# A change to a kernel

A Trainium2 kernel in Tile. Each change is traced through the code before it is run; then its result is given, and at the end why.

## The inputs

From the reference program:

~~~python
D_MODEL = 1024
BATCH = 1
SEQ = 512
DEPTH = 1
D_CONV = 512
CONV_GROUPS = 8
CONV_WIDTH = 3
HG_HEADS = 4
HG_KD = 128
HG_VD = 128
D_HG = HG_HEADS * HG_KD
D_MIX = D_CONV + D_HG
D_IN = 3 * D_CONV + 4 * D_HG
CHUNK = 32
PEER_HEADS = 8
N_KEYS = 128
N_EXPERTS = N_KEYS * N_KEYS
D_QUERY = 256
HALF_Q = D_QUERY // 2
PEER_TOPK = 16
TOKEN_BLOCK = 128
EPS = 1e-6
kernel_name = "hymba_conv_hgrn2_peer_block"
_drawn_inputs = setup_inputs
def setup_inputs(seed: int = 0) -> dict:
    key = jax.random.key(seed)
    ks = jax.random.split(key, 16)
    f32 = jnp.float32
    nrm = lambda k, shp: jax.random.normal(k, shp, f32)
    return {
        "x": nrm(ks[0], (BATCH, SEQ, D_MODEL)),
        "norm_mix": 1.0 + 0.02 * nrm(ks[1], (DEPTH, D_MODEL)),
        "w_in": nrm(ks[2], (DEPTH, D_MODEL, D_IN)) * D_MODEL ** -0.5,
        "conv_w": nrm(ks[3], (DEPTH, CONV_WIDTH, D_CONV)) * CONV_WIDTH ** -0.5,
        "conv_gain": 1.0 + 0.02 * nrm(ks[4], (DEPTH, D_CONV)),
        "hg_lb_logits": 0.1 * nrm(ks[5], (DEPTH + 1, D_HG)),
        "hg_gain": 1.0 + 0.02 * nrm(ks[6], (DEPTH, HG_VD)),
        "w_out": nrm(ks[7], (DEPTH, D_MIX, D_MODEL)) * D_MIX ** -0.5,
        "norm_ffn": 1.0 + 0.02 * nrm(ks[8], (DEPTH, D_MODEL)),
        "peer_wq": nrm(ks[9], (DEPTH, D_MODEL, PEER_HEADS * D_QUERY)) * D_MODEL ** -0.5,
        "peer_keys": nrm(ks[10], (DEPTH, PEER_HEADS, 2, N_KEYS, HALF_Q)) * HALF_Q ** -0.5,
        "peer_u": nrm(ks[11], (DEPTH, N_EXPERTS, D_MODEL)) * D_MODEL ** -0.5,
        "peer_v": nrm(ks[12], (DEPTH, N_EXPERTS, D_MODEL)) * PEER_HEADS ** -0.5,
        "norm_f": 1.0 + 0.02 * nrm(ks[13], (D_MODEL,)),
    }
def setup_inputs(seed=0):
    import zlib
    import numpy as np
    out = dict(_drawn_inputs(seed))
    spreads = {}
    factors = {'conv_gain': 8.456,
     'hg_lb_logits': 5.408,
     'hg_gain': 12.493,
     'norm_ffn': 8.644,
     'norm_f': 7.547}
    for name, (base, spread) in spreads.items():
        noise = np.random.default_rng([zlib.crc32(name.encode()), seed]).standard_normal(out[name].shape)
        drawn = base * np.exp(spread * noise) if base else spread * noise
        out[name] = __import__('jax').numpy.asarray(drawn.astype(out[name].dtype))
    for name, factor in factors.items():
        out[name] = (out[name] * factor).astype(out[name].dtype)
    return out
~~~

## The kernel

This version passes the check below.

~~~python
from contextlib import ExitStack
import numpy as np
import concourse.bacc as bacc
import concourse.bass as bass
import concourse.tile as tile
from concourse import mybir
from concourse.bass_utils import run_bass_kernel_spmd
F32 = mybir.dt.float32
F32R = mybir.dt.float32r
F16 = mybir.dt.float16
I32 = mybir.dt.int32
U32 = mybir.dt.uint32
AF = mybir.ActivationFunctionType
OP = mybir.AluOpType
AX = mybir.AxisListType
PSUM = bass.MemoryType.PSUM
DRAM = bass.MemoryType.DRAM
P = 128
T = 512
D = 1024
ND = D // P
NB = T // P
H = 8
NHP = 2 * H
K = 16
NK = 128
HG = 4
CH = 32
TD = T - P
EPS = 1e-6
QS = 128.0 ** -0.5
GSC = 2.0 ** 14
LOWEST = -3.4028234e38
SPILL = 64
LAG = 3
TAIL = 4
EARLY = 40
PACE = (2.2, 1.0)
E0POS = 0
OFFU = 16
OFFV = 16
GQ = 'scalar'
LQ = 'scalar'
STARTS = (16, 24, 29, 33, 36, 38, 40)
STEPS = (16, 8, 5, 4, 3, 2, 2)
NCAND = 50
OORD = (0, 2, 3, 1)
PRM = dict(norm_mix=0, conv_w=8, conv_gain=20, lb=24, hg_gain=32)
NPRM = 33
def body(ctx, tc, a):
    nc = tc.nc
    V, S, G, PE = nc.vector, nc.scalar, nc.gpsimd, nc.tensor
    def sb(name, bufs=1, **kw):
        return ctx.enter_context(tc.tile_pool(name=name, bufs=bufs, **kw))
    cst = sb("cst")
    hp = sb("hp")
    ws = sb("ws", 4)
    sm = sb("sm", 2)
    dr = sb("dr", space=DRAM)
    psA = sb("psA", 2, space=PSUM)
    def const(name, shape, dt=F32):
        return cst.tile(shape, dt, name=name)
    prm = const("prm", [P, NPRM])
    ident = const("ident", [P, P])
    maskc = const("maskc", [P, P], I32)
    gmask = const("gmask", [P, 2])
    scanm = const("scanm", [P, T])
    ones = const("ones", [P, 2])
    def gain(nm, j):
        return prm[:, PRM[nm] + j:PRM[nm] + j + 1]
    def rstd_of(ms, scale, n, tag="r"):
        v = sm.tile([P, n], F32, tag=tag + "a", name="va")
        V.tensor_scalar(v, ms, scale, EPS, op0=OP.mult, op1=OP.add)
        s = sm.tile([P, n], F32, tag=tag + "s", name="vs")
        S.activation(s, v, AF.Sqrt)
        r = sm.tile([P, n], F32, tag=tag + "r", name="vr")
        V.reciprocal(r, s)
        q = sm.tile([P, n], F32, tag=tag + "q", name="vq")
        V.tensor_mul(q, v, r)
        V.scalar_tensor_tensor(q, r, -0.5, q, op0=OP.mult, op1=OP.mult)
        o = sm.tile([P, n], F32, tag=tag + "o", name="vo")
        V.scalar_tensor_tensor(o, q, 1.5, r, op0=OP.add, op1=OP.mult)
        return o
    def split(src):
        hi = ws.tile([P, D], F32R, tag="hi", name="whi")
        S.activation(hi, src, AF.Copy)
        lo = ws.tile([P, D], F32R, tag="lo", name="wlo")
        V.tensor_sub(lo, src, hi.bitcast(F32))
        return hi, lo
    def wunit(src):
        raw = ring[0]()
        nc.sync.dma_start(out=raw, in_=src)
        return split(raw)
    ring = [None]
    def raw_ring(pool, bufs):
        ring[0] = lambda: pool.tile([P, D], F32, tag="raw", name="wraw", bufs=bufs)
    def mm3(out, l, r, first, last):
        PE.matmul(out, l[0], r[0], start=first, stop=False)
        PE.matmul(out, l[0], r[1], start=False, stop=False)
        PE.matmul(out, l[1], r[0], start=False, stop=last)
    hT = (hp.tile([P, ND, T], F32R, tag="hi", name="hThi"), hp.tile([P, ND, T], F32R, tag="lo", name="hTlo"))
    x1d = dr.tile([NB, P, D], F32, name="x1d")
    h2d = dr.tile([P, D], F32, name="h2d")
    Gd = dr.tile([NK // 4, P, TD // CH, 4, CH], F32, name="Gd")
    Ad = dr.tile([SPILL, P, TD], F32, name="Ad")
    mp = sb("mp", 2)
    front = ExitStack()
    psM = front.enter_context(tc.tile_pool(name="psM", bufs=6, space=PSUM))
    raw_ring(front.enter_context(tc.tile_pool(name="rf", bufs=1)), 4)
    fp = front.enter_context(tc.tile_pool(name="fp", bufs=1))
    ft = front.enter_context(tc.tile_pool(name="ft", bufs=7))
    def ps():
        return psM.tile([P, T], F32, tag="m", name="pm")
    def tmp(n=T):
        return ft.tile([P, T + 4], F32, tag="t", name="tmp")[:, :n]
    def big(tag, shape, dt=F32):
        return fp.tile(shape, dt, tag=tag, name=tag)
    xT = [big(t, [P, 2, T]) for t in ("F", "K", "G", "E1")]
    for t, nm in ((prm, "prm"), (ident, "ident")):
        S.dma_start(out=t, in_=a[nm])
    wraw = []
    for i in range(4):
        nc.sync.dma_start(out=xT[i], in_=a["xt"][:, 2 * i:2 * i + 2, :])
        wraw.append(ring[0]())
        nc.sync.dma_start(out=wraw[i], in_=a["w_in"][16 + i])
    G.memset(ones, 1.0)
    def make_h(dc):
        t = xT[dc // 2][:, dc % 2, :]
        S.activation(hT[0][:, dc, :], t, AF.Copy, scale=gain("norm_mix", dc))
        V.scalar_tensor_tensor(hT[1][:, dc, :], t, gain("norm_mix", dc), hT[0][:, dc, :].bitcast(F32), op0=OP.mult,
                               op1=OP.subtract)
    def proj_mm(o, w, dc):
        sl = slice(dc * P, (dc + 1) * P)
        mm3(o, (w[0][:, sl], w[1][:, sl]), (hT[0][:, dc, :], hT[1][:, dc, :]), dc == 0, dc == ND - 1)
    def proj(unit):
        w = wunit(a["w_in"][unit])
        o = ps()
        for dc in range(ND):
            proj_mm(o, w, dc)
        return o
    wf = []
    for i in range(4):
        make_h(2 * i)
        make_h(2 * i + 1)
        wf.append(split(wraw[i]))
    for t, nm in ((scanm, "scanm"), (maskc, "maskc"), (gmask, "gmask")):
        S.dma_start(out=t, in_=a[nm])
    pf = [ps() for h in range(HG)]
    for r in range(7):
        for h in range(HG):
            dd = r - h
            if 0 <= dd < 4:
                for dc in (2 * dd, 2 * dd + 1):
                    proj_mm(pf[h], wf[h], dc)
    acc = big("E2", [P, 2, T])
    sq = big("Q", [P, 2, T])
    for i in range(4):
        S.activation(sq if i else acc, xT[i], AF.Square)
        if i:
            V.tensor_add(acc, acc, sq)
    V.tensor_add(acc[:, 0, :], acc[:, 0, :], acc[:, 1, :])
    pm = psA.tile([P, T], F32, tag="a", name="pms")
    for tb in range(NB):
        PE.matmul(pm[:, 2 * tb:2 * tb + 2], acc[:, 0, tb * P:(tb + 1) * P], ones, start=True, stop=True)
    rs = rstd_of(pm[:, 0:2 * NB], 1.0 / D, 2 * NB)
    pr = psA.tile([P, T], F32, tag="a", name="prs")
    for tb in range(NB):
        PE.matmul(pr[:, tb * P:(tb + 1) * P], rs[:, 2 * tb:2 * tb + 1].to_broadcast([P, P]), ident, start=True, stop=True)
    rb = big("rb", [P, T])
    S.activation(rb, pr, AF.Copy)
    rb2 = big("rb2", [P, T])
    V.tensor_mul(rb2, rb, rb)
    lbe = sm.tile([P, HG], F32, name="lbe", bufs=1)
    l0, l1 = prm[:, PRM["lb"]:PRM["lb"] + HG], prm[:, PRM["lb"] + HG:PRM["lb"] + 2 * HG]
    lmx = sm.tile([P, HG], F32, name="lmx", bufs=1)
    V.tensor_max(lmx, l0, l1)
    e0 = sm.tile([P, HG], F32, name="e0", bufs=1)
    e1 = sm.tile([P, HG], F32, name="e1", bufs=1)
    V.tensor_sub(e0, l0, lmx)
    V.tensor_sub(e1, l1, lmx)
    S.activation(e0, e0, AF.Exp)
    S.activation(e1, e1, AF.Exp)
    V.tensor_add(e1, e0, e1)
    V.reciprocal(e1, e1)
    V.tensor_mul(lbe, e0, e1)
    lom = sm.tile([P, HG], F32, name="lom", bufs=1)
    V.tensor_scalar(lom, lbe, -1.0, 1.0, op0=OP.mult, op1=OP.add)
    tF, tQ = big("F", [P, HG, T]), big("Q", [P, HG, T])
    for h in range(HG):
        V.tensor_mul(tF[:, h, :], pf[h], rb)
        S.activation(tF[:, h, :], tF[:, h, :], AF.Sigmoid)
        V.tensor_scalar(tF[:, h, :], tF[:, h, :], lom[:, h:h + 1], lbe[:, h:h + 1], op0=OP.mult, op1=OP.add)
    for h in range(HG):
        o = proj(12 + h)
        t = tmp()
        V.tensor_mul(tQ[:, h, :], o, rb)
        S.activation(t, tQ[:, h, :], AF.Sigmoid)
        V.scalar_tensor_tensor(tQ[:, h, :], tQ[:, h, :], QS, t, op0=OP.mult, op1=OP.mult)
    v = big("v", [P, NB, HG * P])
    vw = [wunit(a["w_v"][i]) for i in range(3)]
    pv = [ps() for _ in range(NB)]
    for i in range(4):
        w = vw[i] if i < 3 else wunit(a["w_v"][i])
        for tb in range(NB):
            for k in range(2):
                dc = 2 * i + k
                mm3(pv[tb], (hT[0][:, dc, tb * P:(tb + 1) * P], hT[1][:, dc, tb * P:(tb + 1) * P]),
                    (w[0][:, k * T:(k + 1) * T], w[1][:, k * T:(k + 1) * T]), dc == 0, dc == ND - 1)
    for tb in range(NB):
        S.activation(v[:, tb, :], pv[tb], AF.Copy, scale=rs[:, 2 * tb:2 * tb + 1])
    gs = big("gs", [P, HG, T])
    for h in range(HG):
        o = proj(24 + h)
        t = tmp()
        V.tensor_mul(gs[:, h, :], o, rb)
        S.activation(t, gs[:, h, :], AF.Sigmoid)
        V.scalar_tensor_tensor(gs[:, h, :], gs[:, h, :], gain("hg_gain", 0), t, op0=OP.mult, op1=OP.mult)
    tK, tG = big("K", [P, HG, T]), big("G", [P, HG, T])
    tE1, tE2 = big("E1", [P, HG, T]), big("E2", [P, HG, T])
    dec = sm.tile([P, HG, NB * 4], F32, name="dec", bufs=1)
    for h in range(HG):
        V.tensor_scalar(tK[:, h, :], tF[:, h, :], -1.0, 1.0, op0=OP.mult, op1=OP.add)
        S.activation(tF[:, h, :], tF[:, h, :], AF.Ln)
        V.tensor_tensor_scan(tG[:, h, :], scanm, tF[:, h, :], 0.0, op0=OP.mult, op1=OP.add)
    for h in range(HG):
        g3 = tG[:, h, :].rearrange("p (n c) -> p n c", c=CH)
        S.activation(tE1[:, h, :], tG[:, h, :], AF.Exp)
        S.activation(tE2[:, h, :], tG[:, h, :], AF.Exp, scale=-1.0)
        V.tensor_sub(tF[:, h, :].rearrange("p (n c) -> p n c", c=CH),
                     g3[:, :, CH - 1:CH].to_broadcast([P, T // CH, CH]), g3)
        S.activation(tF[:, h, :], tF[:, h, :], AF.Exp)
        V.tensor_copy(dec[:, h, :], tE1[:, h, :].rearrange("p (n c) -> p n c", c=CH)[:, :, CH - 1])
        V.tensor_mul(tQ[:, h, :], tQ[:, h, :], tE1[:, h, :])
        V.tensor_mul(tE2[:, h, :], tE2[:, h, :], tK[:, h, :])
        V.tensor_mul(tF[:, h, :], tF[:, h, :], tK[:, h, :])
    keT = big("K", [P, NB, HG * P])
    At = big("G", [P, NB, HG, P])
    G.memset(At, 0.0)
    mixT = (big("mhi", [P, ND, T], F32R), big("mlo", [P, ND, T], F32R))
    Sst = [tmp().rearrange("p (h c) -> p h c", h=HG)]
    G.memset(Sst[0], 0.0)
    osn = big("E1", [P, NB, HG, P])
    def hgrn_pre(tb):
        o = ps()
        for h in range(HG):
            PE.transpose(o[:, h * P:(h + 1) * P], tF[:, h, tb * P:(tb + 1) * P], ident)
        S.activation(keT[:, tb, :], o, AF.Copy)
        o = ps()
        for h in range(HG):
            PE.matmul(o[:, h * P:(h + 1) * P], tE2[:, h, tb * P:(tb + 1) * P], tQ[:, h, tb * P:(tb + 1) * P],
                      start=True, stop=True)
        V.copy_predicated(At[:, tb, :, :], maskc[:, None, :].to_broadcast([P, HG, P]),
                          o.rearrange("p (h c) -> p h c", h=HG))
    def hgrn_state(tb):
        st = []
        new = big(("F", "E2")[tb % 2], [P, 4, HG, P])
        for j in range(4):
            n = 4 * tb + j
            st.append(Sst[0])
            if n == 4 * NB - 1:
                break
            u = ps()
            r = slice(j * CH, (j + 1) * CH)
            for h in range(HG):
                PE.matmul(u[:, h * P:(h + 1) * P], keT[r, tb, h * P:(h + 1) * P], v[r, tb, h * P:(h + 1) * P],
                          start=True, stop=True)
            s = new[:, j, :, :]
            if n == 0:
                S.activation(s.rearrange("p h c -> p (h c)"), u, AF.Copy)
            else:
                for h in range(HG):
                    V.scalar_tensor_tensor(s[:, h, :], Sst[0][:, h, :], dec[:, h, n:n + 1], u[:, h * P:(h + 1) * P],
                                           op0=OP.mult, op1=OP.add)
            Sst[0] = s
        return st
    def hgrn_out(tb, st):
        ms = sm.tile([P, HG], F32, tag="oms", name="oms")
        os_ = []
        for h in range(HG):
            o = psA.tile([P, T], F32, tag="a", name="po")[:, :P]
            PE.matmul(o, At[:, tb, h, :], v[:, tb, h * P:(h + 1) * P], start=True, stop=False)
            for j in range(4):
                PE.matmul(o[j * CH:(j + 1) * CH, :], tQ[:, h, tb * P + j * CH:tb * P + (j + 1) * CH],
                          st[j][:, h, :], start=False, stop=True, tile_position=(0, j * CH))
            os_.append(osn[:, tb, h, :])
            S.activation(os_[h], o, AF.Copy)
            S.activation(tmp(P), os_[h], AF.Square, accum_out=ms[:, h:h + 1])
        r = rstd_of(ms, 1.0 / P, HG, "o")
        for h in range(HG):
            V.tensor_scalar(os_[h], os_[h], r[:, h:h + 1], None, op0=OP.mult)
        return os_
    def hgrn_mix(tb, os_):
        pt = ps()
        for h in range(HG):
            PE.transpose(pt[:, h * P:(h + 1) * P], os_[h], ident)
        cs = slice(tb * P, (tb + 1) * P)
        t = tmp()
        t3 = t.rearrange("p (h c) -> p h c", h=HG)
        V.tensor_mul(t3, pt.rearrange("p (h c) -> p h c", h=HG), gs[:, :, cs])
        S.activation(mixT[0][:, 4:8, cs], t3, AF.Copy)
        V.tensor_sub(mixT[1][:, 4:8, cs], t3, mixT[0][:, 4:8, cs].bitcast(F32))
    def conv_c(fc):
        pc = proj(fc)
        c = tmp()
        V.tensor_mul(c, pc, rb2)
        return c
    def conv_h(fc, c):
        ph = proj(4 + fc)
        u = tmp(T + 4)
        G.memset(u[:, 0:4], 0.0)
        V.tensor_mul(u[:, 4:], c, ph)
        y = tmp()
        cw = [gain("conv_w", 4 * j + fc) for j in range(3)]
        V.tensor_scalar(y, u[:, 2:T + 2], cw[0], None, op0=OP.mult)
        V.scalar_tensor_tensor(y, u[:, 3:T + 3], cw[1], y, op0=OP.mult, op1=OP.add)
        V.scalar_tensor_tensor(y, u[:, 4:T + 4], cw[2], y, op0=OP.mult, op1=OP.add)
        V.tensor_mul(y, y, rb)
        return y
    def conv_b(fc, y):
        pb = proj(8 + fc)
        yb = tmp()
        V.tensor_mul(yb, pb, y)
        sq = tmp()
        S.activation(sq, yb, AF.Square)
        return yb, sq
    def conv_norm(yb, sq):
        pm = psA.tile([P, T], F32, tag="a", name="pc")
        for tb in range(NB):
            PE.matmul(pm[:, 2 * tb:2 * tb + 2], sq[:, tb * P:(tb + 1) * P], gmask, start=True, stop=True)
        r = rstd_of(pm[:, :2 * NB], 1.0 / 64, 2 * NB, "c")
        rx = tmp()
        S.activation(rx.rearrange("p (g c) -> p g c", c=64), r.unsqueeze(2).to_broadcast([P, 2 * NB, 64]), AF.Copy)
        return yb, rx
    def conv_mix(fc, yb, rx):
        pr = psA.tile([P, T], F32, tag="a", name="pc")
        for tb in range(NB):
            PE.matmul(pr[:, tb * P:(tb + 1) * P], rx[:, tb * P:(tb + 1) * P], ident, start=True, stop=True)
        t = tmp()
        V.scalar_tensor_tensor(t, yb, gain("conv_gain", fc), pr, op0=OP.mult, op1=OP.mult)
        S.activation(mixT[0][:, fc, :], t, AF.Copy)
        V.tensor_sub(mixT[1][:, fc, :], t, mixT[0][:, fc, :].bitcast(F32))
    late = None
    c = conv_c(0)
    for tb in range(NB):
        hgrn_pre(tb)
    for tb in range(NB):
        st = hgrn_state(tb)
        if late:
            late = (tb - 1,) + conv_norm(*late)
        y = conv_h(tb, c)
        os_ = hgrn_out(tb, st)
        if late:
            conv_mix(*late)
        late = conv_b(tb, y)
        if tb < NB - 1:
            c = conv_c(tb + 1)
            hgrn_mix(tb, os_)
    nfb = fp.tile([P, D], F32, tag="v", name="nfb")
    nc.sync.dma_start(out=nfb, in_=a["norm_ffn"].to_broadcast([P, D]))
    x1 = [big(t, [P, 2, D]) for t in ("F", "K")]
    for tb in range(NB):
        S.dma_start(out=x1[tb // 2][:, tb % 2, :], in_=a["x"][tb * P:(tb + 1) * P, :])
    po = [ps() for _ in range(NB)]
    def out_mm(w, i, tb):
        for k in range(2):
            dc = 2 * i + k
            mm3(po[tb], (mixT[0][:, dc, tb * P:(tb + 1) * P], mixT[1][:, dc, tb * P:(tb + 1) * P]),
                (w[0][:, k * T:(k + 1) * T], w[1][:, k * T:(k + 1) * T]), i == 0 and k == 0, i == OORD[-1] and k == 1)
    def res(tb, hf):
        return x1[tb // 2][:, tb % 2, hf * T:(hf + 1) * T]
    wo = {i: wunit(a["w_out"][0, i]) for i in OORD}
    for tb in range(NB):
        out_mm(wo[0], 0, tb)
    late = (NB - 1,) + conv_norm(*late)
    for tb in range(NB - 1):
        out_mm(wo[2], 2, tb)
    hgrn_mix(NB - 1, os_)
    conv_mix(*late)
    for i, tbs in ((3, (0, 1, 2, 3)), (2, (3,)), (1, (0, 1, 2, 3))):
        for tb in tbs:
            out_mm(wo[i], i, tb)
    ms = sm.tile([P, 2, NB], F32, tag="ms2", name="ms2")
    for tb in range(NB):
        V.tensor_add(res(tb, 0), res(tb, 0), po[tb])
        S.activation(tmp(), res(tb, 0), AF.Square, accum_out=ms[:, 0, tb:tb + 1])
    po = [ps() for _ in range(NB)]
    wo = {i: wunit(a["w_out"][1, i]) for i in OORD}
    def uchunk(c):
        w = wunit(a["u_l"][c])
        o = psA.tile([P, T], F32, tag="a", name="pa")[:, :TD]
        for dc in range(ND):
            sl = slice(dc * P, (dc + 1) * P)
            mm3(o, (w[0][:, sl], w[1][:, sl]), (h2T[0][:, dc, P:], h2T[1][:, dc, P:]), dc == 0, dc == ND - 1)
        gl = mp.tile([P, TD], F32, tag="gl", name="gl", bufs=LAG + 1)
        S.activation(gl, o, AF.Gelu)
        if c < SPILL:
            G.dma_start(out=Ad[c], in_=gl)
        return gl
    h2T = (hp.tile([P, ND, T], F32R, tag="hi", name="h2Thi"), hp.tile([P, ND, T], F32R, tag="lo", name="h2Tlo"))
    h2s = [fp.tile([P, D], F32, tag=t, name="h2s") for t in ("gs", "Q", "G", "E1")]
    def ffn_norm(tb):
        V.tensor_add(res(tb, 1), res(tb, 1), po[tb])
        S.activation(tmp(), res(tb, 1), AF.Square, accum_out=ms[:, 1, tb:tb + 1])
        m = sm.tile([P, 1], F32, tag="m1", name="m1")
        V.tensor_add(m, ms[:, 0, tb:tb + 1], ms[:, 1, tb:tb + 1])
        r = rstd_of(m, 1.0 / D, 1)
        nc.sync.dma_start(out=x1d[tb], in_=x1[tb // 2][:, tb % 2, :])
        for hf in range(2):
            V.scalar_tensor_tensor(h2s[tb][:, hf * T:(hf + 1) * T], res(tb, hf), r, nfb[:, hf * T:(hf + 1) * T],
                                   op0=OP.mult, op1=OP.mult)
    def ffn_t(tb):
        for hf in range(2):
            pt = ps()
            for j in range(4):
                PE.transpose(pt[:, j * P:(j + 1) * P], h2s[tb][:, (4 * hf + j) * P:(4 * hf + j + 1) * P], ident)
            d3 = (slice(None), slice(4 * hf, 4 * hf + 4), slice(tb * P, (tb + 1) * P))
            p3 = pt.rearrange("p (j c) -> p j c", j=4)
            S.activation(h2T[0][d3], p3, AF.Copy)
            V.tensor_sub(h2T[1][d3], p3, h2T[0][d3].bitcast(F32))
    seq = (1, 2, 3, 0)
    for n, tb in enumerate(seq):
        for i in OORD:
            out_mm(wo[i], i, tb)
        ffn_norm(tb)
        if n >= 2:
            ffn_t(seq[n - 2])
    ffn_t(seq[2])
    nc.sync.dma_start(out=h2d, in_=h2s[0])
    uchunk(0)
    ffn_t(seq[3])
    wq0 = [wunit(a["wq"][i]) for i in range(2)]
    front.close()
    kp = sb("kp")
    e_i32 = kp.tile([P, H * K], I32, name="e_i32")
    gate0 = kp.tile([P, H * K], F32, name="gate0")
    act0 = kp.tile([P, H * K], F32, name="act0")
    w0 = kp.tile([P, H * K], F32, name="w0")
    h2n = kp.tile([P, D], F32, name="h2n")
    y0 = kp.tile([P, D], F32, name="y0")
    S.dma_start(out=h2n, in_=h2d)
    G.memset(y0, 0.0)
    sel = ExitStack()
    psS = sel.enter_context(tc.tile_pool(name="psS", bufs=6, space=PSUM))
    raw_ring(sel.enter_context(tc.tile_pool(name="rs", bufs=1)), 8)
    sp = sel.enter_context(tc.tile_pool(name="sp", bufs=1))
    s2 = sel.enter_context(tc.tile_pool(name="s2", bufs=2))
    def ps():
        return psS.tile([P, T], F32, tag="m", name="pm")
    keys = sp.tile([P, NHP, NK], F32, name="keys")
    S.dma_start(out=keys, in_=a["keys"])
    iota4 = sp.tile([P, NK, 4], F16, name="iota4")
    S.dma_start(out=iota4, in_=a["iota4"])
    iota16 = sp.tile([P, K], F16, name="iota16")
    S.dma_start(out=iota16, in_=a["iota16"])
    topv = [sp.tile([P, H, 2, K], F32, name="tv%d" % tb) for tb in range(NB)]
    topi = [sp.tile([P, H, 2, K], U32, name="ti%d" % tb) for tb in range(NB)]
    def top16(src, n, vout, iout):
        V.max(vout[:, 0:8], src)
        V.max_index(iout[:, 0:8], vout[:, 0:8], src)
        r = s2.tile([P, n], F32, tag="mr%d" % n, name="mr")
        V.match_replace(r, vout[:, 0:8], src, LOWEST)
        V.max(vout[:, 8:16], r)
        V.max_index(iout[:, 8:16], vout[:, 8:16], r)
    def query(i):
        w = wq0[i] if i < 2 else wunit(a["wq"][i])
        o = ps()
        for dc in range(ND):
            sl = slice(dc * P, (dc + 1) * P)
            mm3(o, (w[0][:, sl], w[1][:, sl]), (h2T[0][:, dc, :], h2T[1][:, dc, :]), dc == 0, dc == ND - 1)
        q = s2.tile([P, T], F32, tag="A", name="q")
        S.activation(q, o, AF.Copy)
        return q
    def scores(i, q):
        o = ps()
        for tb in range(NB):
            PE.matmul(o[:, tb * NK:(tb + 1) * NK], q[:, tb * P:(tb + 1) * P], keys[:, i, :], start=True, stop=True)
        s = s2.tile([P, NB, NK], F32, tag="B1", name="s")
        S.activation(s.rearrange("p a b -> p (a b)"), o, AF.Copy)
        for tb in (1, 2, 3, 0):
            top16(s[:, tb, :], NK, topv[tb][:, i // 2, i % 2, :], topi[tb][:, i // 2, i % 2, :])
    def pick(tbs):
        n = len(tbs) * H
        cf = sp.tile([P, len(tbs), H, K], F16, tag="cf", name="cf")
        gs = []
        for j, tb in enumerate(tbs):
            v1, v2 = topv[tb][:, :, 0, :], topv[tb][:, :, 1, :]
            cand = s2.tile([P, H, NCAND], F32, tag="B2", name="cand")
            for a0, st, m in ((0, 0, 16), (1, 16, 8), (2, 24, 5), (3, 29, 4), (4, 33, 3)):
                V.tensor_add(cand[:, :, st:st + m], v2[:, :, 0:m], v1[:, :, a0:a0 + 1].to_broadcast([P, H, m]))
            V.tensor_add(cand[:, :, 36:42].rearrange("p h (x y) -> p h x y", y=2),
                         v1[:, :, 5:8].unsqueeze(3).to_broadcast([P, H, 3, 2]),
                         v2[:, :, 0:2].unsqueeze(2).to_broadcast([P, H, 3, 2]))
            V.tensor_add(cand[:, :, 42:50], v1[:, :, 8:16], v2[:, :, 0:1].to_broadcast([P, H, 8]))
            cv = s2.tile([P, H, K], F32, tag="cv", name="cv")
            ci = s2.tile([P, H, K], U32, tag="ci", name="ci")
            for h in range(H):
                top16(cand[:, h, :], NCAND, cv[:, h, :], ci[:, h, :])
            g = sp.tile([P, H, K], F32, tag="g%d" % j, name="g")
            V.tensor_sub(g, cv, cv[:, :, 0:1].to_broadcast([P, H, K]))
            S.activation(g, g, AF.Exp)
            gsum = sp.tile([P, H], F32, tag="gsum", name="gsum")
            V.tensor_reduce(gsum, g, axis=AX.X, op=OP.add)
            V.reciprocal(gsum, gsum)
            V.tensor_mul(g, g, gsum.unsqueeze(2).to_broadcast([P, H, K]))
            gs.append(g.rearrange("p h k -> p (h k)"))
            V.tensor_copy(cf[:, j, :, :], ci)
        cf = cf.rearrange("p j h k -> p (j h k)")
        pa = sp.tile([P, n * K], F16, tag="pa", name="pa")
        pb = sp.tile([P, n * K], F16, tag="pb", name="pb")
        for j, (st, stp) in enumerate(zip(STARTS, STEPS)):
            m2 = s2.tile([P, n * K], F16, tag="B1", name="m2")
            if j:
                m = s2.tile([P, n * K], F16, tag="A", name="m")
                V.tensor_scalar(m, cf, float(st), None, op0=OP.is_ge)
                V.tensor_add(pa, pa, m)
            else:
                V.tensor_scalar(pa, cf, float(st), None, op0=OP.is_ge)
            V.tensor_scalar(m2, cf, float(st), float(stp), op0=OP.is_ge, op1=OP.mult)
            V.tensor_sub(pb, pb if j else cf, m2)
        V.scalar_tensor_tensor(pa, cf, -34.0, pa, op0=OP.add, op1=OP.max)
        V.scalar_tensor_tensor(pb, cf, 42.0, pb, op0=OP.is_lt, op1=OP.mult)
        return pa, pb, gs
    def lookup(tb, j, picked):
        pa, pb, gs = picked
        idx = []
        for p_, pos in ((0, pa), (1, pb)):
            pos = pos[:, j * H * K:(j + 1) * H * K]
            ti = s2.tile([P, H, K], F16, tag="tif", name="tif")
            V.tensor_copy(ti, topi[tb][:, :, p_, :])
            oh = sp.tile([P, H * K, K], F16, tag="oh", name="oh")
            V.tensor_tensor(oh, pos.unsqueeze(2).to_broadcast([P, H * K, K]),
                            iota16[:, None, :].to_broadcast([P, H * K, K]), OP.is_equal)
            oh4 = oh.rearrange("p (h k) j -> p h k j", h=H)
            V.tensor_mul(oh4, oh4, ti.unsqueeze(2).to_broadcast([P, H, K, K]))
            V.tensor_add(oh[:, :, 0:8], oh[:, :, 0:8], oh[:, :, 8:16])
            V.tensor_add(oh[:, :, 0:4], oh[:, :, 0:4], oh[:, :, 4:8])
            V.tensor_add(oh[:, :, 0:2], oh[:, :, 0:2], oh[:, :, 2:4])
            ix = sp.tile([P, H * K], F32, tag="ix%d" % p_, name="ix")
            V.tensor_add(ix, oh[:, :, 0], oh[:, :, 1])
            idx.append(ix)
        return idx[0], idx[1], gs[j]
    def experts0():
        i1, i2, g = lookup(0, 0, pick((0,)))
        V.scalar_tensor_tensor(e_i32, i1, float(NK), i2, op0=OP.mult, op1=OP.add)
        V.tensor_copy(gate0, g)
    gt = {}
    picked = []
    def pick_dense():
        picked.append(pick((1, 2, 3)))
    def gate_t(tb):
        i1, i2, g = lookup(tb, tb - 1, picked[0])
        o = ps()
        for j, t in enumerate((i1, i2, g)):
            PE.transpose(o[:, j * P:(j + 1) * P], t, ident)
        r = s2.tile([P, 4, P], F16, tag="gt", name="gt")
        S.activation(r[:, 0:2, :].rearrange("p a b -> p (a b)"), o[:, 0:2 * P], AF.Copy)
        S.activation(r[:, 2, :], o[:, 2 * P:3 * P], AF.Copy, scale=GSC)
        V.scalar_tensor_tensor(r[:, 3, :], o[:, 2 * P:3 * P], GSC, r[:, 2, :], op0=OP.mult, op1=OP.subtract)
        gt[tb] = r
    stg = {}
    def gate_m(tb, b):
        r = gt[tb]
        def view(j):
            return r[:, j, b * 16:(b + 1) * 16].rearrange("p (q t) -> p q t", t=4).unsqueeze(2).to_broadcast(
                [P, 4, NK, 4])
        io = iota4[:, None, :, :].to_broadcast([P, 4, NK, 4])
        A = s2.tile([P, 4, NK, 4], F16, tag="A", name="A")
        B1 = s2.tile([P, 4, NK, 4], F16, tag="B1", name="B1")
        B2 = s2.tile([P, 4, NK, 4], F16, tag="B2", name="B2")
        V.tensor_tensor(A, io, view(0), OP.is_equal)
        V.tensor_tensor(B1, io, view(1), OP.is_equal)
        V.tensor_mul(B2, B1, view(3))
        V.tensor_mul(B1, B1, view(2))
        if b % 2 == 0:
            stg[0] = s2.tile([P, NK // 4, 4, CH], F32, tag="stg", name="stg")
        st = stg[0].rearrange("p g c t -> p t (g c)")
        for q in range(4):
            o = ps()
            o3 = o.rearrange("p (t i) -> p t i", t=4)
            for t in range(4):
                PE.matmul(o3[:, t, :], A[:, q, :, t], B2[:, q, :, t], start=True, stop=False)
                PE.matmul(o3[:, t, :], A[:, q, :, t], B1[:, q, :, t], start=False, stop=True)
            t0 = (b % 2) * 16 + q * 4
            S.activation(st[:, t0:t0 + 4, :], o3, AF.Copy, scale=1.0 / GSC)
        if b % 2 == 1:
            blk = (tb - 1) * 4 + b // 2
            G.dma_start(out=Gd[:, :, blk].rearrange("g p c t -> p g (c t)"),
                        in_=stg[0].rearrange("p g c t -> p g (c t)"))
    prev = None
    for i in range(NHP):
        q = query(i)
        if i:
            scores(i - 1, prev)
        prev = q
    scores(NHP - 1, prev)
    def rows(tab, j):
        t = ring[0]()
        G.indirect_dma_start(out=t, out_offset=None, in_=a[tab],
                             in_offset=bass.IndirectOffsetOnAxis(ap=e_i32[:, j:j + 1], axis=0))
        return t
    def gu(j):
        r = rows("u", j)
        if j % 16 < OFFU:
            V.tensor_mul(r, r, h2n)
            S.activation(r, r, AF.Copy, accum_out=act0[:, j:j + 1])
        else:
            V.scalar_tensor_tensor(r, r, 1.0, h2n, op0=OP.mult, op1=OP.mult, accum_out=act0[:, j:j + 1])
        if j % 16 == 15:
            s = slice(j - 15, j + 1)
            S.activation(w0[:, s], act0[:, s], AF.Gelu)
            V.tensor_mul(w0[:, s], w0[:, s], gate0[:, s])
    def gv(j):
        r = rows("v", j)
        if j % 16 < OFFV:
            S.activation(r, r, AF.Copy, scale=w0[:, j:j + 1])
            V.tensor_add(y0, y0, r)
        else:
            V.scalar_tensor_tensor(y0, r, w0[:, j:j + 1], y0, op0=OP.mult, op1=OP.add)
    slots = [(gu, j) for j in range(16)]
    for b in range(1, 8):
        for j in range(16):
            slots += [(gu, 16 * b + j), (gv, 16 * b - 16 + j)]
    slots += [(gv, 112 + j) for j in range(16)]
    slots = slots[::-1]
    def take(n):
        for _ in range(n):
            if slots:
                f, j = slots.pop()
                f(j)
    work = [(30.0, pick_dense, ())]
    if E0POS == 0:
        work = [(14.0, experts0, ())] + work
    for tb in (1, 2, 3):
        work.append((8.0, gate_t, (tb,)))
        for b in range(8):
            work.append((4.6, gate_m, (tb, b)))
        if E0POS == tb:
            work.append((14.0, experts0, ()))
    total = sum(w[0] for w in work)
    done, nu, ng = 0.0, 1, 0
    for cost, f, args in work:
        f(*args)
        done += cost
        while nu < SPILL and nu < SPILL * done / total:
            uchunk(nu)
            nu += 1
        while f is gate_m and ng < EARLY * done / total:
            take(1)
            ng += 1
    gls = {}
    for k in range(LAG):
        gls[SPILL + k] = uchunk(SPILL + k)
    sel.close()
    psY = sb("psY", 1, space=PSUM)
    raw_ring(sb("rm", 1), 12)
    vp = sb("vp", 2)
    yp = [[psY.tile([P, T], F32, name="y%d%d" % (tb, hf)) for hf in range(2)] for tb in range(3)]
    Gt = {}
    def gload(g):
        Gt[g] = vp.tile([P, TD // CH, 4, CH], F32, tag="G", name="Gt", bufs=3)
        getattr(nc, GQ).dma_start(out=Gt[g].rearrange("p b c t -> p (b c t)"), in_=Gd[g].rearrange("p b c t -> p (b c t)"))
    def vchunk(c, gl):
        if gl is None:
            gl = vp.tile([P, TD], F32, tag="glr", name="glr", bufs=4)
            getattr(nc, LQ).dma_start(out=gl, in_=Ad[c])
        vh, vl = wunit(a["v_l"][c])
        w = vp.tile([P, TD], F32, tag="w", name="w", bufs=4)
        V.tensor_mul(w.rearrange("p (b t) -> p b t", t=CH), gl.rearrange("p (b t) -> p b t", t=CH),
                     Gt[c // 4][:, :, c % 4, :])
        wh = vp.tile([P, TD], F32R, tag="wh", name="wh", bufs=4)
        S.activation(wh, w, AF.Copy)
        wl = vp.tile([P, TD], F32R, tag="wl", name="wl", bufs=4)
        V.tensor_sub(wl, w, wh.bitcast(F32))
        return wh, wl, vh, vl
    def vmm(ops, tb, first, last):
        wh, wl, vh, vl = ops
        ts_ = slice(tb * P, (tb + 1) * P)
        for hf in range(2):
            cs = slice(hf * T, (hf + 1) * T)
            mm3(yp[tb][hf], (wh[:, ts_], wl[:, ts_]), (vh[:, cs], vl[:, cs]), first, last)
    order = list(range(SPILL, NK)) + list(range(SPILL))
    gload(order[0] // 4)
    gload(order[0] // 4 + 1)
    acc_ = 0.0
    tail = []
    for n, c in enumerate(order):
        if n % 4 == 0 and n // 4 + 2 < NK // 4:
            gload(order[n + 8] // 4)
        if SPILL + n + LAG < NK:
            gls[SPILL + n + LAG] = uchunk(SPILL + n + LAG)
            acc_ += PACE[0]
        else:
            acc_ += PACE[1]
        ops = vchunk(c, gls.pop(c, None))
        if n < NK - TAIL:
            for tb in range(3):
                vmm(ops, tb, n == 0, False)
        else:
            tail.append(ops)
        k = int(acc_)
        acc_ -= k
        take(k)
    take(len(slots))
    nfb = vp.tile([P, D], F32, name="nfb", bufs=1)
    S.dma_start(out=nfb, in_=a["norm_f"].to_broadcast([P, D]))
    def finish(tb, ys):
        xx = vp.tile([P, D], F32, tag="xx", name="xx")
        S.dma_start(out=xx, in_=x1d[tb])
        ms = sm.tile([P, 2], F32, tag="fms", name="fms")
        jk = vp.tile([P, D], F32, tag="jk", name="jk", bufs=2)
        for hf in range(2):
            cs = slice(hf * T, (hf + 1) * T)
            V.tensor_add(xx[:, cs], xx[:, cs], ys[hf])
            S.activation(jk[:, cs], xx[:, cs], AF.Square, accum_out=ms[:, hf:hf + 1])
        m = sm.tile([P, 1], F32, tag="m1", name="m1")
        V.tensor_add(m, ms[:, 0:1], ms[:, 1:2])
        r = rstd_of(m, 1.0 / D, 1, "f")
        for hf in range(2):
            cs = slice(hf * T, (hf + 1) * T)
            V.scalar_tensor_tensor(xx[:, cs], xx[:, cs], r[:, 0:1], nfb[:, cs], op0=OP.mult, op1=OP.mult)
            nc.sync.dma_start(out=a["out"][tb * P:(tb + 1) * P, cs], in_=xx[:, cs])
    finish(0, [y0[:, 0:T], y0[:, T:]])
    for tb in range(3):
        for n, ops in enumerate(tail):
            vmm(ops, tb, False, n == TAIL - 1)
        finish(tb + 1, yp[tb])
def kernel(x, norm_mix, w_in, conv_w, conv_gain, hg_lb_logits, hg_gain, w_out, norm_ffn, peer_wq, peer_keys,
           peer_u, peer_v, norm_f):
    c = np.ascontiguousarray
    x, norm_mix, w_in, conv_w, conv_gain, hg_lb_logits, hg_gain, w_out, norm_ffn, peer_wq, peer_keys, peer_u, \
        peer_v, norm_f = (np.asarray(t) for t in (
            x, norm_mix, w_in, conv_w, conv_gain, hg_lb_logits, hg_gain, w_out, norm_ffn, peer_wq, peer_keys,
            peer_u, peer_v, norm_f))
    w = w_in[0]
    def cols(m, n):
        return c(m.reshape(ND, P, n, P).transpose(2, 1, 0, 3).reshape(n, P, D))
    def wide(m):
        return c(m.reshape(4, 2, P, T).transpose(0, 2, 1, 3).reshape(4, P, D))
    pos = np.arange(P)
    prm = np.concatenate([norm_mix[0].reshape(8, P), conv_w[0].reshape(12, P), conv_gain[0].reshape(4, P),
                          hg_lb_logits.reshape(8, P), hg_gain[0].reshape(1, P)], axis=0).T
    ins = dict(
        x=c(x[0]),
        xt=c(x[0].T.reshape(ND, P, T).transpose(1, 0, 2)),
        prm=c(prm),
        w_in=cols(w, 28),
        w_v=wide(w[:, 2560:3072]),
        w_out=c(np.stack([wide(w_out[0][:, :T]), wide(w_out[0][:, T:])])),
        wq=cols(peer_wq[0], 16),
        keys=c(peer_keys[0].reshape(NHP, NK, P).transpose(2, 0, 1)),
        u=c(peer_u[0]),
        v=c(peer_v[0]),
        u_l=c(peer_u[0].reshape(NK, NK, ND, P).transpose(1, 3, 2, 0).reshape(NK, P, D)),
        v_l=c(peer_v[0].reshape(NK, NK, D).transpose(1, 0, 2)),
        norm_ffn=c(norm_ffn[0].reshape(1, D)),
        norm_f=c(norm_f.reshape(1, D)),
        ident=np.eye(P, dtype=np.float32),
        maskc=c(((pos[:, None] <= pos[None, :]) & (pos[:, None] // CH == pos[None, :] // CH)).astype(np.int32)),
        gmask=c((pos[:, None] // 64 == np.arange(2)[None, :]).astype(np.float32)),
        scanm=c(np.broadcast_to((np.arange(T) % CH != 0).astype(np.float32), (P, T))),
        iota4=c(np.broadcast_to(pos[None, :, None], (P, P, 4)).astype(np.float16)),
        iota16=c(np.broadcast_to(np.arange(K)[None, :], (P, K)).astype(np.float16)),
    )
    nc = bacc.Bacc("TRN2", target_bir_lowering=False, num_devices=1)
    a = {n: nc.dram_tensor("in_%s_dram" % n, t.shape, mybir.dt.from_np(t.dtype), kind="ExternalInput").ap()
         for n, t in ins.items()}
    a["out"] = nc.dram_tensor("out_0_dram", (T, D), F32, kind="ExternalOutput").ap()
    with tile.TileContext(nc, schedule_with_timeline_sim=True) as tc, ExitStack() as ctx:
        body(ctx, tc, a)
    r = run_bass_kernel_spmd(nc, [{"in_%s_dram" % n: t for n, t in ins.items()}], core_ids=[0])
    return r.results[0]["out_0_dram"].reshape(1, T, D)
~~~

## The check

Each version is built for the chip and then run in the instruction-level simulator with its race detector on. The run must end, and the outputs must be finite and agree with the reference within bounds. A version can fail by a data race, a semaphore race, a deadlock, NaN or inf, wrong values, a read of memory that it has not written, or a refusal by the build. The simulator fills memory that was never written with NaN and refuses most reads of bytes that still belong to an earlier tile. Tile gives a tile its slot at its first write; tiles of one tag take their slots in the order in which the code first writes them, while other ready work may be reordered; a deadlock over slots is found when the kernel is built.

## Change 1, to the kernel above

~~~diff
--- before.py
+++ after.py
@@ -31,15 +31,15 @@
 QS = 128.0 ** -0.5
 GSC = 2.0 ** 14
 LOWEST = -3.4028234e38
-SPILL = 64
+SPILL = 72
 LAG = 3
 TAIL = 4
-EARLY = 40
-PACE = (2.2, 1.0)
-E0POS = 0
-OFFU = 16
-OFFV = 16
-GQ = 'scalar'
+EARLY = 30
+PACE = (2.65, 1.1)
+E0POS = 3
+OFFU = 0
+OFFV = 0
+GQ = 'gpsimd'
 LQ = 'scalar'
 STARTS = (16, 24, 29, 33, 36, 38, 40)
 STEPS = (16, 8, 5, 4, 3, 2, 2)
~~~

### Trace

1. The diff has one hunk, all of it module constants. `SPILL` 64 to 72 alters the shape of `Ad`, the `uchunk` loop bound, `order` and `gls`. `EARLY` 40 to 30 alters how many slots `take(1)` pops inside the selection phase. `PACE` alters how many slots each main-loop trip takes. `E0POS` 0 to 3 alters where `experts0` stands in `work`, which touches `e_i32` and `gate0`. `OFFU` and `OFFV` 16 to 0 choose the branches in `gu` and `gv` (tag "raw", `act0`, `y0`). `GQ` scalar to gpsimd moves the loads of `Gt` (tag "G", 3 slots).

2. `SPILL`: `Ad = dr.tile([SPILL, P, TD], ...)` grows to 72 rows in DRAM, and `if c < SPILL` writes rows 0 to 71. `order` is 72..127 followed by 0..71, still 128 entries. `order[0] // 4` is 18 and 72 divides by 4, so each group of four chunks shares one `Gt` entry. At n=0, groups 18 and 19 are loaded and `order[8] // 4` is 20. At n=56, c=0, and group 0 was loaded at n=48. The last load is n=116 with `order[124]`=68, group 17. No index leaves the list.

3. Does `gls` still fit its 4 slots? Before the main loop `uchunk` runs for 72, 73 and 74. At n=0 it runs for 75 and `vchunk` pops 72, so four are live. At n=52, 72+52+3=127 is the last; at n=53 the test fails. From n=56, `gls.pop(c, None)` gives None and `Ad[c]` is read, with c from 0 to 71, all spilled. Does the spill loop reach 72? At the end done equals total up to floating rounding, and `nu < SPILL * done / total` admits nu=71 even if the quotient falls slightly under 72. This closes.

4. `GQ`: `getattr(nc, GQ).dma_start(out=Gt[g]..., in_=Gd[g]...)` becomes a load from the GpSimd queue. Both sides are F32, so neither cast nor transpose is involved. `Gd` is written by `G.dma_start(out=Gd[:, :, blk]...)` from the same queue. The Trainium skill's page "DMA: Bandwidth & Descriptors" says two DMAs through one queue are not ordered, so a completion wait is needed. `Gd` is a tile of pool `dr`, and Tile tracks its write and read and places that wait. Tag "G" has three slots; at n=4 the fourth group takes the slot of the first, whose last reader, the `V.tensor_mul` for n=3, is already issued.

5. `OFFU` = 0: `j % 16 < 0` is never true, so each `gu` runs `V.scalar_tensor_tensor(r, r, 1.0, h2n, ..., accum_out=act0[:, j:j + 1])`. Both inputs are SBUF fp32 tiles starting at partition 0, and the output exactly overlays the first input. `OFFV` = 0: `V.scalar_tensor_tensor(y0, r, w0[:, j:j + 1], y0, ...)` is a chain through `y0`, which `G.memset(y0, 0.0)` wrote. These operands are legal for VectorE. Dropping the ScalarE forms removes no writer of any tile that is read later.

6. `PACE`: trips n=0..52 add 2.65 each, 140.45; the remaining 75 add 1.1 each, 82.5. About 222 are taken. There are 256 slots, about 30 go early, and `take(len(slots))` drains what is left. Every `gu` and `gv` is issued once.

7. `E0POS` with `EARLY`. The printed work list is now `[(30.0, pick_dense, ())]`, then for tb=1: `gate_t`, eight `gate_m`; the same for tb=2 and tb=3; then, because `E0POS == tb` at tb=3, `(14.0, experts0, ())`. `experts0` is the last entry. Total is 30 + 3*(8 + 36.8) + 14 = 178.4.

8. Do any slots get taken before that last entry? The line is `while f is gate_m and ng < EARLY * done / total: take(1)`. Nothing in it tests whether `experts0` has run. First `gate_m`, tb=1, b=0: done = 42.6, 30*42.6/178.4 = 7.16, so eight takes. A middle one, tb=2, b=3: done = 30+44.8+8+18.4 = 101.2, quotient 17.02, so ng reaches 18. The last `gate_m`, tb=3, b=7: done = 164.4, quotient 27.6, so ng = 28. All 28 pops precede `experts0`.

9. What do those pops read? `slots[::-1]` with `pop()` yields `gu(0)` first. It calls `rows("u", 0)`, whose `G.indirect_dma_start` takes `ap=e_i32[:, 0:1]`. Who wrote `e_i32` by then? The only writer is `V.scalar_tensor_tensor(e_i32, i1, float(NK), i2, ...)` in `experts0`. The tile comes from `kp`, made after `front.close()`, and nothing presets it. Tile derives dependencies from the order of the code, so the later write cannot become the producer of the earlier read; it is ordered after it as a write after read. The gather uses indices that were never produced.

10. The same holds for `gate0`: `gu(15)` is the sixteenth pop, and its `V.tensor_mul(w0[:, s], w0[:, s], gate0[:, s])` reads `gate0[:, 0:16]` before `V.tensor_copy(gate0, g)`. In the version with `E0POS` 0, `experts0` is first in `work`, so both tiles were filled before the first `gate_m`.

11. Space: in the selection phase the pools keep the same tags and bufs, and the main phase likewise. Only DRAM grows, by eight rows of `Ad`.

12. Weighing: steps 2 to 6 close. Step 9 is certain on every schedule, since program order itself puts eight or more gathers before the only write of `e_i32`. The gather meets it first, ahead of the `gate0` read and ahead of any wrong output. Garbage indices could also leave the table's bounds, which falls in the same class. The forecast is a read of memory never written; the smaller alternative is that the build itself refuses a tile read before its first write.

Verdict before the run: it reads memory that it has not written, or goes out of bounds (chance of passing: 2 in 100).

### Result

The version read memory that it had not written, or went out of bounds.

~~~text
RuntimeError: Attempt to read data for sbuf tensor e_i32_2208 (id: 311) accessed memory that's potentially conflicting with
  - wraw_2141 (line 96, 
~~~

## Trying a fix

Step 9 found it: e_i32_2208 (id 311) is the index tile that the gathers read before experts0 writes it. Line 96 belongs to wraw_2141, the conflicting raw tile; the message is cut after it. Step 10's gate0 read needs the same order.

~~~diff
--- before.py
+++ after.py
@@ -633,8 +633,8 @@
     for tb in (1, 2, 3):
         work.append((8.0, gate_t, (tb,)))
+        if E0POS == tb:
+            work.append((14.0, experts0, ()))
         for b in range(8):
             work.append((4.6, gate_m, (tb, b)))
-        if E0POS == tb:
-            work.append((14.0, experts0, ()))
     total = sum(w[0] for w in work)
     done, nu, ng = 0.0, 1, 0
@@ -645,5 +645,5 @@
             uchunk(nu)
             nu += 1
-        while f is gate_m and ng < EARLY * done / total:
+        while f is gate_m and args[0] >= E0POS and ng < EARLY * done / total:
             take(1)
             ng += 1
~~~

With E0POS 3, experts0 follows gate_t(3), the last reader of the dense pa and pb, so their single slots are free. Pops start at gate_m(3, 0), after e_i32 and gate0 are written: 25 at done 146.2, about 30 by the end. No tile or tag is added. The risks are that burst through the eight raw slots and an unseen fault in the GpSimd loads; program order shows no cycle. Chance of passing: 88 in 100.

The patched version passed the check.

The run confirms that the two hunks together pass; neither was tested alone, and the patched version was not run on a chip. The patch cures the fault: each early pop now follows `experts0`. It gives up early pops during the blocks of tb=1 and tb=2, and `experts0` no longer comes after the last eight `gate_m`. Leaving it last and holding all pops until the main loop would also order the reads.

## Why change 1 failed

The deciding rule is one of program order: Tile orders a read after a write only when the write stands earlier in program order, and here the only write of `e_i32` stood after the reads. Before the change, `experts0` as first entry of `work` protected them; the pop loop never asked for it. A chip would be harmed (not run): leftover bits would serve as row indices, giving wrong or out-of-range rows in `act0` and `y0`.

The trace in hindsight. Steps 8 and 9 decided it, and both hold. The recounts agree: 7.16 gives eight takes, 17.02 gives 18, and 27.6 gives 28. The run settles the doubt left in step 12: the build accepted the program and the simulator stopped at the read. It also bears out that the gather is met first. Step 10's second fault, in `gate0`, is real in the code and absent from the patched version, because its pops start only at `gate_m` of tb=3, after `experts0`. There 30 slots go early and the main loop takes step 6's 222, so `take(len(slots))` drains the last four of 256.

To carry over. When a constant moves a producer later in a work list, find every loop that drains consumers between list entries, and count how many are popped before the producer runs.
